# A change to a kernel

A Trainium2 kernel in raw Bass. Each change is traced through the code before it is run; then its result is given, and at the end why.

## The inputs

From the reference program:

~~~python
D_MODEL = 1024
BATCH = 1
SEQ = 512
DEPTH = 1
MIX_WIDTH = D_MODEL
CONV_WIDTH = MIX_WIDTH // 2
CONV_GROUPS = 8
CONV_K = 3
RET_WIDTH = MIX_WIDTH - CONV_WIDTH
RET_HEADS = 4
RET_HEAD_DIM = RET_WIDTH // RET_HEADS
RET_CHUNK = 128
ROPE_BASE = 10000.0
D_FF = 4 * D_MODEL
NORM_EPS = 1e-6
IN_COLS = 3 * CONV_WIDTH + 4 * RET_WIDTH
HEAD_DIM = 64
N_FOX_HEADS = 8
N_DSA_HEADS = 8
N_IDX_HEADS = 4
IDX_DIM = 64
TOPK_MAX = 256
Q_BLOCK = 128
N_BUCKETS = 32
MAX_DISTANCE = 128
D_FF_2 = 4 * D_MODEL
EPS = 1e-6
FOX_W = N_FOX_HEADS * HEAD_DIM
DSA_W = N_DSA_HEADS * HEAD_DIM
SPLIT_SIZES = [
    FOX_W, FOX_W, FOX_W,
    N_FOX_HEADS,
    DSA_W, DSA_W, DSA_W,
    N_IDX_HEADS * IDX_DIM,
    IDX_DIM,
    N_IDX_HEADS,
    D_MODEL, D_MODEL,
]
D_IN = int(sum(SPLIT_SIZES))
SPLIT_POINTS = [int(v) for v in np.cumsum(SPLIT_SIZES)[:-1]]
_drawn_inputs = setup_inputs
def setup_inputs(seed=0):
    out = dict(first_inputs(seed))
    for name, value in second_inputs(seed + 1).items():
        if name != "x":
            out[name + "_2"] = value
    return out
def setup_inputs(seed=0):
    import zlib
    import numpy as np
    out = dict(_drawn_inputs(seed))
    spreads = {}
    factors = {'ret_norm_g': 2.887,
     'g_norm1_2': 5.156,
     'b_forget_2': 7.234,
     'g_norm2_2': 3.928,
     'g_final_2': 2.906}
    for name, (base, spread) in spreads.items():
        noise = np.random.default_rng([zlib.crc32(name.encode()), seed]).standard_normal(out[name].shape)
        drawn = base * np.exp(spread * noise) if base else spread * noise
        out[name] = __import__('jax').numpy.asarray(drawn.astype(out[name].dtype))
    for name, factor in factors.items():
        out[name] = (out[name] * factor).astype(out[name].dtype)
    return out
~~~

## The kernel

This version passes the check below. Parts that the changes do not touch are left out, as marked.

~~~python
from contextlib import ExitStack
import concourse.bass as bass
import numpy as np
from concourse import mybir
F32 = mybir.dt.float32
F32R = mybir.dt.float32r
BF16 = mybir.dt.bfloat16
ALU = mybir.AluOpType
ACT = mybir.ActivationFunctionType
P = 128
T = 512
NT = T // P
D = 1024
KC = D // P
QW = D // 2
NQ = QW // P
DFF = 4 * D
NF = DFF // D
HEADS = 8
HD = 64
IDX_HEADS = 4
TOPK = min(256, T // 4)
EPS = 1e-6
SLOTS = 4
AHEAD = 2
BUCKETS = 32
NREL = T + P
MASKED = -3.0e38
TAKEN = -3.4e38
SA, SB, TR, OU = 4, 5, 6, 7
TURNS = (TR, 3)
W1_CB, W1_CC, W1_CH, W1_RQ, W1_RK, W1_RV, W1_RG = [n * QW for n in range(7)]
SPLITS = [QW] * 3 + [HEADS] + [QW] * 3 + [IDX_HEADS * HD, HD, IDX_HEADS, D, D]
(W2_FQ, W2_FK, W2_FV, W2_F, W2_DQ, W2_DK, W2_DV, W2_QI, W2_KI, W2_WI, W2_GF, W2_GD) = [
    sum(SPLITS[:n]) for n in range(12)]
# ... lines 36 to 38 left out
VAT = {}
_n = 0
for _name, _rows in VECS:
    VAT[_name] = _n
    _n += _rows
NVEC = _n
# ... lines 45 to 51 left out
TAT = {}
# ... lines 53 to 68 left out
    half = P // 2
# ... lines 70 to 78 left out
def selection_plan(shares):
    rounds = [(i, n) for i in range(1, NT) for n in range(TOPK // 8)]
    total = sum(i + 1.5 for i, _ in rounds)
    plan, done, part, upto = [[] for _ in shares], 0.0, 0, shares[0]
    for i, n in rounds:
        while part < len(shares) - 1 and done / total * sum(shares) >= upto:
            part += 1
            upto += shares[part]
        plan[part].append((i, n))
        done += i + 1.5
    return plan
# ... lines 90 to 93 left out
def wait(eng, sem, n):
    if not isinstance(n, int) or n > 0:
        eng.wait_ge(sem, n)
class Stage:
    def __init__(self, before, n, k, dmas=()):
        self.base = [b + (before.n if before and s < before.k else 0)
                     for s, b in enumerate(before.base if before else [1] * SLOTS)]
        self.raws = [b + (16 * before.n * before.dmas[s] if before and s < before.k else 0)
                     for s, b in enumerate(before.raws if before else [0] * SLOTS)]
        self.n, self.k = n, k
        self.dmas = list(dmas) or [1] * SLOTS
    def turn(self, s, i):
        return self.base[s] + i
    def landed(self, s, i):
        return self.raws[s] + 16 * self.dmas[s] * (i + 1)
def build(nc, tab, x, norm1_g, w_in, conv_w, conv_norm_g, ret_norm_g, w_out, norm2_g, w_up, w_down,
          final_norm_g, c_2, w_ada_2, b_ada_2, g_norm1_2, w_in_2, b_forget_2, rel_bias_2,
          w_branch_fox_2, w_branch_dsa_2, w_out_2, g_norm2_2, w_mlp1_2, w_mlp2_2, g_final_2, out):
    ds = bass.ds
    rows = {"norm1_g": norm1_g, "conv_w": conv_w, "conv_norm_g": conv_norm_g, "ret_norm_g": ret_norm_g,
            "norm2_g": norm2_g, "final_norm_g": final_norm_g, "c_2": c_2, "g_norm1_2": g_norm1_2,
            "g_norm2_2": g_norm2_2, "g_final_2": g_final_2, "b_ada_2": b_ada_2}
    st_ret = Stage(None, NQ, 4)
    st_conv = Stage(st_ret, NQ, 3)
# ... lines 118 to 124 stand in the diff
    bias_rows = nc.dram_tensor("bias_rows", [HEADS, P, NREL], F32).ap()
    forget_rows = nc.dram_tensor("forget_rows", [HEADS, T], F32).ap()
    ctx = ExitStack()
    with ctx:
        def sb(name, shape, dt=F32, where=ctx):
            return where.enter_context(nc.sbuf_tensor(name, shape, dt))
        sems = {}
        def sem(name):
            if name not in sems:
                sems[name] = ctx.enter_context(nc.semaphore(name))
# ... lines 135 to 141 stand in the diff
        ident = small[:, TAT["ident"]:TAT["ident"] + P]
        group64 = small[:, TAT["group64"]:TAT["group64"] + P]
        identb, causalb = sb("identb", [P, P], BF16), sb("causalb", [P, P], BF16)
        ones = sb("ones", [P, P])
        epsc, spare = sb("epsc", [P, 1]), sb("spare", [P, 1])
        vec = sb("vec", [P, NVEC])
        ada = sb("ada", [P, 6 * KC])
        gain1, gain2 = sb("gain1", [P, KC]), sb("gain2", [P, KC])
        gsq = sb("gsq", [P, KC])
# ... lines 151 to 154 left out
        top8 = sb("top8", [P, 8])
# ... lines 156 to 158 left out
        one = ExitStack()
# ... lines 160 to 174 left out
        prod, ycv = sb("prod", [P, T + 2], where=mix), sb("ycv", [P, T], where=mix)
        r1 = sb("r1", [P, T], where=mix)
        ccs, r1sq = vf, qf
        mix.close()
        adaw = sb("adaw", [P, 2, 6 * D // 4], where=one)
        gones = sb("gones", [P, P], where=one)
        one.close()
        pre = ExitStack()
        vrow = sb("vrow", [NVEC, P], where=pre)
        oneh = sb("oneh", [BUCKETS, NREL], where=pre)
        rbias = sb("rbias", [BUCKETS, HEADS], where=pre)
# ... lines 186 to 197 stand in the diff
        fw = sb("fw", [P, T], where=index)
        index.close()
        prob = sb("prob", [P, 2, T], where=two)
        probt = sb("probt", [P, NT, T], where=two)
        two.close()
        last = ExitStack()
        otok = sb("otok", [P, NT, D], where=last)
        last.close()
        ps = ctx.enter_context(nc.psum_tensor("ps", [P, 8, T], F32))
        raw_ready = [sem(f"raw_ready{s}") for s in range(SLOTS)]
        hi_ready = [sem(f"hi_ready{s}") for s in range(SLOTS)]
        lo_ready = [sem(f"lo_ready{s}") for s in range(SLOTS)]
        used = [sem(f"used{s}") for s in range(SLOTS)]
        bank_free = [sem(f"bank_free{s}") for s in range(SLOTS)]
        block = ctx.enter_context(nc.Block())
        @block.sync
        def _(sp):
            def load(st, s, i, *pairs):
                if st.raws[s] == 0:
                    sp.wait_ge(sem("x_in0"), 16)
                else:
                    sp.wait_ge(raw_ready[s], st.raws[s])
                wait(sp, lo_ready[s], st.turn(s, i))
                dst = raw[:, s, :].rearrange("p (k m) -> p k m", k=KC)
                for cut, src in pairs:
                    sp.dma_start(cut(dst), src).then_inc(raw_ready[s], 16)
            def whole(dst):
                return dst
            def cols(w, at, n=P):
                return w.rearrange("(k p) n -> p k n", p=P)[:, :, ds(at, n)]
# ... lines 228 to 263 left out
            def mlp(st, up, down, with_ada):
                with sp.Fori(0, NF) as q:
                    for d in range(2):
                        with sp.Fori(0, 2) as i:
                            for s in range(4):
                                if d == 0:
                                    src = cols(up, q * D + i * 4 * P + s * P)
                                else:
                                    src = down.rearrange("(q k p) n -> q p k n", q=NF, p=P)[
# ... lines 273 to 275 left out
                                if with_ada and s % 2:
                                    b = s // 2
                                    sp.wait_ge(sem(f"ada_used{b}"), q * 4 + 2 * d + i + 1)
                                    sp.wait_ge(sem("mix_done"), 1)
                                    src = w_ada_2.rearrange("(q k p) n -> q k p n", q=NF, p=P)[
# ... lines 281 to 283 left out
            mlp(st_mlp, w_up, w_down, True)
            load(st_idx, 0, 0, (whole, cols(w_in_2, W2_QI)))
            load(st_idx, 1, 0, (whole, cols(w_in_2, W2_QI + P)))
            load(st_idx, 2, 0, (lambda d: d[:, :, 0:HD], cols(w_in_2, W2_KI, HD)),
                 (lambda d: d[:, :, HD:HD + HEADS], cols(w_in_2, W2_F, HEADS)),
# ... lines 289 to 310 stand in the diff
                     (lambda d: d[:, NQ:KC, :], cols(w_branch_dsa_2, m * P)))
            with sp.Fori(0, KC // 4) as i:
                for s in range(4):
                    load(st_out2, s, i, (whole, cols(w_out_2, i * 4 * P + s * P)))
            mlp(st_mlp2, w_mlp1_2, w_mlp2_2, False)
            for i in range(NT):
                sp.wait_ge(sem("otok0"), i + 1)
                sp.wait_ge(sem("otok1"), i + 1)
                sp.dma_start(out[0, i * P:(i + 1) * P, :], otok[:, i, :]).then_inc(sem("out"), 16)
            sp.wait_ge(sem("out"), 16 * NT)
        @block.gpsimd
        def _(pool):
            for s in range(SLOTS):
                pool.sem_inc(lo_ready[s], 1)
            pool.memset(ones[:], 1.0).then_inc(sem("const"), 1)
            pool.memset(epsc[:], EPS).then_inc(sem("const"), 1)
            def lo(st, s, i):
# ... lines 328 to 334 stand in the diff
                else:
                    with pool.Fori(0, st.n) as i:
                        for s in range(st.k):
                            lo(st, s, i)
        @block.tensor
        def _(pe):
            def unit(st, s, i, r_hi, r_lo, chunk_ready=None, part=(0, KC), cols=P, ks=range(KC), bank=None,
                     opens=True, closes=True):
                bank = s if bank is None else bank
                if opens:
                    pe.wait_ge(lo_ready[s], st.turn(s, i) + 1)
                    wait(pe, bank_free[s], st.turn(s, i))
                last = None
                for k in ks[part[0]:part[1]]:
                    if chunk_ready:
                        chunk_ready(k)
                    c = slice(k * P, k * P + cols)
                    for w, r in ((w_hi, r_hi), (w_hi, r_lo), (w_lo, r_hi)):
                        last = pe.matmul(ps[0:cols, bank, :], w[:, s, c], r[:, k, :],
                                         start=(k == ks[0] and w is w_hi and r is r_hi),
                                         stop=(k == ks[-1] and w is w_lo))
                if closes:
                    last.then_inc(used[s], 1)
# ... lines 358 to 399 left out
            def turn_v(src, dst_sem):
                for i in range(NT):
                    last = pe.transpose(ps[:, TR, i * P:(i + 1) * P], src[:, i * P:(i + 1) * P], ident)
                last.then_inc(sem(dst_sem), 1)
# ... lines 404 to 500 left out
            def ada_columns(m0, m1, done):
                for m in range(m0, m1):
                    last = pe.matmul(ps[:, SB, m:m + 1], acc[:, m * P:(m + 1) * P], ones[:, 0:1], start=True, stop=True)
# ... lines 504 to 519 left out
            def turn_wi():
                pe.wait_ge(sem("fw_ready"), 1)
                for i in range(NT):
                    last = pe.transpose(ps[:, TR, i * 64:i * 64 + 32 + IDX_HEADS],
                                        fw[0:32 + IDX_HEADS, i * P:(i + 1) * P],
                                        ident[0:32 + IDX_HEADS, 0:32 + IDX_HEADS])
                last.then_inc(sem("wi_turned"), 1)
            def idx_scores(n):
# ... lines 528 to 531 left out
                if n >= 2:
                    pe.wait_ge(sem("relu_ready"), n - 1)
                b = HD * (h % 2)
                pe.matmul(ps[:, SA + n % 2, 0:(i + 1) * P], qi[b:b + HD, h // 2, i * P:(i + 1) * P],
# ... lines 536 to 550 stand in the diff
                else:
# ... lines 552 to 582 stand in the diff
                    t_step(p, 2 * a + 1)
# ... lines 584 to 622 stand in the diff
                for b, k0 in ((2, 0), (SA, NQ)):
                    for k in range(k0, k0 + NQ):
                        pe.wait_ge(sem("att_y"), k + 1)
                        c = slice(k * P, (k + 1) * P)
                        for w, r in ((w_hi, y_hi), (w_hi, y_lo), (w_lo, y_hi)):
                            last = pe.matmul(ps[:, b, :], w[:, 2, c], r[:, k, :],
# ... lines 629 to 635 stand in the diff
                unit(st_bra, 1, m, u_hi, u_lo)
                branch(m)
            two_units(st_out2, 0, m_hi, m_lo, lambda k: pe.wait_ge(sem("m_ready"), k + 1))
            for s in range(2, 4):
                unit(st_out2, s, 0, m_hi, m_lo)
# ... lines 641 to 651 left out
            for s in range(4):
                unit(st_mlp2, s, NF * 4 - 1, y_hi, y_lo)
                pe.wait_ge(sem("x_gained"), s + 1)
                for i in range(NT):
                    last = turn_out(s, i)
# ... lines 657 to 666 left out
            for i in range(NT):
                last = pe.matmul(ps[:, 3, i:i + 1], nsq[:, (KC - 1) % 2, i * P:(i + 1) * P], ones[:, 0:1],
# ... lines 669 to 678 left out
        def _(act):
            def ahead(st, s, i):
                t = s + AHEAD
                if t >= st.k:
                    t, i = t - st.k, i + 1
                act.wait_ge(raw_ready[t], st.landed(t, i))
                wait(act, used[t], st.turn(t, i))
                act.activation(w_hi[:, t, :], raw[:, t, :], ACT.Copy).then_inc(hi_ready[t], 1)
# ... lines 687 to 875 left out
            act.sem_inc(bank_free[2], 1)
            for s in range(3):
                act.wait_ge(bank_free[s], st_idx.turn(s, 0) + 1)
                act.sem_inc(sem("qi_ready"), 1)
            act.wait_ge(sem("fgate_abs"), 1)
            act.activation(nt[0:HEADS, 1, :], nt[0:HEADS, 1, :], ACT.Exp, scale=-1.0).then_inc(sem("fgate_exp"), 1)
# ... lines 882 to 884 left out
            def relu(n):
                i = n // IDX_HEADS + 1
                if n == 0:
                    act.wait_ge(sem("x_final"), KC)
                act.wait_ge(sem("idx_s"), n + 1)
                if n >= 2:
# ... lines 891 to 954 stand in the diff
                act.activation(nsq[:, s, :], ps[:, s, :], ACT.Sigmoid).then_inc(sem("gate_ready"), 1)
                act.wait_ge(sem("gate_ready"), 2 * m + s + 1)
                act.sem_inc(bank_free[s], 1)
            def m_round(m):
# ... lines 959 to 970 stand in the diff
            ahead(st_bra, 2, 0)
            m_round(0)
            with act.Fori(1, KC) as m:
                ahead(st_bra, 0, m)
                gate(0, m)
                ahead(st_bra, 1, m)
# ... lines 977 to 995 left out
        def _(dve):
# ... lines 997 to 1012 left out
            def norm(name, gain, shift):
# ... lines 1014 to 1033 left out
                for m in range(KC):
# ... lines 1035 to 1039 left out
                    else:
                        dve.wait_ge(sem("norm_shift"), m + 1)
                        dve.scalar_tensor_tensor(nt[:, m % 3, :], xres[:, m, :], gain(m), nsq[:, m % 2, :],
                                                 ALU.mult, ALU.add).then_inc(sem("norm_t"), 1)
# ... lines 1044 to 1046 left out
            def col(name):
                return lambda m: vec[:, VAT[name] + m:VAT[name] + m + 1]
            for s in range(SLOTS):
                dve.sem_inc(bank_free[s], 1)
            for b in range(2):
                dve.sem_inc(sem(f"ada_used{b}"), 1)
            dve.sem_inc(sem("acc_done"), 1)
# ... lines 1054 to 1060 stand in the diff
            def gained_lo(name, m, at):
                dve.wait_ge(sem("norm_hi"), before(name) + m + 1)
                dve.scalar_tensor_tensor(u_lo[:, m, :], xres[:, m, :], col(at)(m), u_hi[:, m, :],
                                         ALU.mult, ALU.subtract).then_inc(sem("norm_u"), 1)
# ... lines 1065 to 1074 left out
            dve.reciprocal(r1[:], r1[:]).then_inc(sem("norm_rinv"), 1)
# ... lines 1076 to 1153 left out
            def conv(j):
# ... lines 1155 to 1164 left out
                dve.wait_ge(used[2], st_conv.turn(2, j) + 1)
                dve.tensor_tensor(ycv[:], ps[:, 2, :], ycv[:], ALU.mult).then_inc(bank_free[2], 1)
                dve.wait_ge(bank_free[2], st_conv.turn(2, j) + 1)
                dve.tensor_tensor(ycv[:], ycv[:], r1[:], ALU.mult).then_inc(sem("ycv_done"), 1)
            def conv_norm(p):
# ... lines 1170 to 1172 left out
                dve.scalar_tensor_tensor(nt[:, 0, :], ycv[:], vec[:, ds(VAT["conv_norm_g"] + p, 1)], sg[:],
                                         ALU.mult, ALU.mult).then_inc(sem("conv_t"), 1)
                dve.wait_ge(sem("conv_hi"), p + 1)
                dve.tensor_tensor(y_lo[:, ds(p, 1), :], nt[:, 0:1, :], y_hi[:, ds(p, 1), :], ALU.subtract
# ... lines 1177 to 1188 stand in the diff
                conv_norm(j - 1)
                conv(j)
            conv_norm(NQ - 1)
            dve.wait_ge(sem("ycv_ready"), NQ)
            dve.sem_inc(sem("mix_done"), 1)
            def add(st, n, s, i, m, scale, done):
                dve.wait_ge(used[s], st.turn(s, n) + 1)
                dve.wait_ge(bank_free[s], st.turn(s, n))
                dve.scalar_tensor_tensor(xres[:, ds(m, 1), :], ps[:, s:s + 1, :], scale, xres[:, ds(m, 1), :],
                                         ALU.mult, ALU.add).then_inc(sem(done), 1)
                dve.wait_ge(sem(done), i + 1)
                dve.sem_inc(bank_free[s], 1)
# ... lines 1201 to 1234 left out
                    dve.tensor_tensor(gain1[:], gain1[:], vec[:, VAT["final_norm_g"]:VAT["final_norm_g"] + KC],
                                      ALU.mult).then_inc(sem("gains"), 1)
            def mlp(st, name, scale, with_ada, next_norm, factor=None):
# ... lines 1238 to 1290 left out
                with dve.Fori(first, NF - 1) as q:
                    up(q)
                    with dve.Fori(0, 2) as i:
                        down(q, i)
                up(NF - 1)
                clear_total(next_norm)
                for i in range(2):
# ... lines 1298 to 1305 stand in the diff
            norm("n3", lambda m: gain1[:, m:m + 1], shift=0)
            modulation(1)
# ... lines 1308 to 1315 left out
            dve.wait_ge(sem("masks"), 2)
            dve.tensor_copy(sel[:, 0, 0:P], causalb[:]).then_inc(sem("sel_ready"), 1)
# ... lines 1318 to 1320 left out
            dve.tensor_scalar(nt[0:HEADS, 1, :], f, bfor[:, 0:1], None, ALU.add).then_inc(sem("fgate_z"), 1)
            dve.tensor_scalar(nt[0:HEADS, 2, :], f, bfor[:, 0:1], 0.0, ALU.add, ALU.min).then_inc(sem("fgate_z"), 1)
            dve.wait_ge(sem("fgate_z"), 2)
            dve.scalar_tensor_tensor(nt[0:HEADS, 1, :], nt[0:HEADS, 2, :], -2.0, nt[0:HEADS, 1, :],
                                     ALU.mult, ALU.add).then_inc(sem("fgate_abs"), 1)
            dve.memset(nrs[0:HEADS, :], 1.0).then_inc(sem("fgate_abs"), 1)
            dve.wait_ge(sem("wi_turned"), 1)
            for i in range(NT):
                last = dve.tensor_scalar(wtok[:, IDX_HEADS * i:IDX_HEADS * (i + 1)],
                                         ps[:, TR, i * 64 + 32:i * 64 + 32 + IDX_HEADS], IDX_HEADS ** -0.5, None, ALU.mult)
            last.then_inc(sem("wtok_ready"), 1)
# ... lines 1332 to 1336 left out
            dve.tensor_tensor_scan(nt[0:HEADS, 0, :], nrs[0:HEADS, :], nt[0:HEADS, 2, :], 0.0, ALU.mult, ALU.add
                                   ).then_inc(sem("fgate_log"), 1)
            dve.wait_ge(sem("fgate_log"), 2)
# ... lines 1340 to 1348 stand in the diff
                if h == 0:
                    dve.tensor_scalar(wk, nsq[:, n % 2, 0:keys], w, 0.0, ALU.mult, ALU.add).then_inc(sem("idx_acc"), 1)
                else:
                    dve.wait_ge(sem("idx_acc"), n)
                    dve.scalar_tensor_tensor(wk, nsq[:, n % 2, 0:keys], w, wk, ALU.mult, ALU.add
                                             ).then_inc(sem("idx_acc"), 1)
                if h == IDX_HEADS - 1:
# ... lines 1356 to 1370 stand in the diff
                dve.wait_ge(sem("att_exp"), 8 * p + n + 1)
                dve.reciprocal(rinv[:, n:n + 1], rowsum[:, n:n + 1]).then_inc(sem("att_rinv"), 1)
# ... lines 1373 to 1431 stand in the diff
                dve.tensor_tensor(nt[:, 0, :], ps[:, 2, :], nsq[:, 0, :], ALU.mult).then_inc(sem("gated"), 1)
                dve.tensor_tensor(nt[:, 1, :], ps[:, SA, :], nsq[:, 1, :], ALU.mult).then_inc(sem("gated"), 1)
                dve.wait_ge(sem("gated"), 2 * m + 2)
                dve.sem_inc(bank_free[2], 1)
                dve.tensor_tensor(nt[:, 2, :], nt[:, 0, :], nt[:, 1, :], ALU.add).then_inc(sem("merged"), 1)
# ... lines 1437 to 1469 left out
~~~

## The check

Each version is built for the chip and then run in the instruction-level simulator with its race detector on. The run must end, and the outputs must be finite and agree with the reference within bounds. A version can fail by a data race, a semaphore race, a deadlock, NaN or inf, wrong values, a read of memory that it has not written, or a refusal by the build. The simulator fills memory that was never written with NaN and refuses most reads of bytes that still belong to an earlier tile.

## Change 1, to the kernel above

~~~diff
--- before.py
+++ after.py
@@ -118,7 +118,8 @@
     st_out = Stage(st_conv, KC // 4, 4)
     st_mlp = Stage(st_out, NF * 4, 4)
     st_idx = Stage(st_mlp, 1, 3, [1, 1, 3])
-    st_att = Stage(st_idx, 2 * NQ, 3)
+    st_val = Stage(st_idx, 2, 4)
+    st_att = Stage(st_val, 2 * NQ, 2)
     st_bra = Stage(st_att, KC, 3, [1, 1, 2, 1])
     st_out2 = Stage(st_bra, KC // 4, 4)
     st_mlp2 = Stage(st_out2, NF * 4, 4)
@@ -135,7 +136,12 @@
             return sems[name]
         xres = sb("xres", [P, KC, T])
         u_hi, u_lo = sb("u_hi", [P, KC, T], F32R), sb("u_lo", [P, KC, T], F32R)
-        y_hi, y_lo = sb("y_hi", [P, KC, T], F32R), sb("y_lo", [P, KC, T], F32R)
+        y_hi = sb("y_hi", [P, KC, T], F32R)
+        scores = ExitStack()
+        sb("y_lo_front", [P, NQ, T], where=scores)
+        work = sb("work", [P, NT - 1, T], where=scores)
+        scores.close()
+        y_lo = sb("y_lo", [P, KC, T], F32R)
         raw = sb("raw", [P, SLOTS, KC * P])
         w_hi, w_lo = sb("w_hi", [P, SLOTS, KC * P], F32R), sb("w_lo", [P, SLOTS, KC * P], F32R)
         small = sb("small", [P, SMALL])
@@ -186,12 +192,12 @@
         pre.close()
         two = ExitStack()
         merge = ExitStack()
-        ftab, btab = sb("ftab", [P, HEADS, T], where=merge), sb("btab", [P, HEADS, T], where=merge)
+        vtoks = sb("vtoks", [P, 2, NT, QW], where=merge)
+        q_up, q_dn = sb("q_up", [P, 4, T], F32R, where=merge), sb("q_dn", [P, 4, T], F32R, where=merge)
         merge.close()
         m_hi, m_lo = sb("m_hi", [P, KC, T], F32R, where=two), sb("m_lo", [P, KC, T], F32R, where=two)
-        qa, ka = sb("qa", [P, T], where=two), sb("ka", [P, T], where=two)
-        va, vatok = sb("va", [P, T], where=two), sb("vatok", [P, NT, P], where=two)
-        work = sb("work", [P, NT - 1, T], where=two)
+        k_both = sb("k_both", [P, 4, T], F32R, where=two)
+        tab2 = sb("tab2", [P, 4, T], where=two)
         sel = sb("sel", [P, NT, T], BF16, where=two)
         index = ExitStack()
         qi, ki = sb("qi", [P, 2, T], where=index), sb("ki", [P, T], where=index)
@@ -289,22 +295,35 @@
                  (lambda d: d[:, :, HD + 32:HD + 32 + IDX_HEADS], cols(w_in_2, W2_WI, IDX_HEADS)))
             sp.wait_ge(sem("ada_sum"), 2)
             sp.wait_ge(sem("brow_out"), 16 * NQ)
-            sp.dma_start(btab[:], bass.AP(bias_rows.tensor, P - 1, [[NREL - 1, P], [P * NREL, HEADS], [1, T]])
-                         ).then_inc(sem("btab_in"), 16)
-            def att_loads(g, at3, n, slots=range(3)):
-                for s in slots:
-                    load(st_att, s, n, (whole, cols(w_in_2, at3[s] + g * P)))
-            att_loads(0, (W2_FV, W2_FQ, W2_FK), 0)
-            att_loads(1, (W2_FV, W2_FQ, W2_FK), 1, (0, 1))
+            def value_loads(r, at):
+                for s in range(SLOTS):
+                    load(st_val, s, r, (lambda d: d.rearrange("p k m -> p (k m)").rearrange("p (k m) -> p k m", k=2),
+                                        w_in_2.rearrange("(k p) n -> p k n", p=P)[:, 2 * s:2 * s + 2, at:at + QW]))
+            def att_loads(g):
+                at_q, at_k = (W2_FQ, W2_FK) if g < NQ else (W2_DQ, W2_DK)
+                load(st_att, 0, g, (whole, cols(w_in_2, at_q + g % NQ * P)))
+                load(st_att, 1, g, (whole, cols(w_in_2, at_k + g % NQ * P)))
+            def tab_load(p):
+                if p >= 2:
+                    sp.wait_ge(sem("att_logit"), 8 * (p - 1))
+                dst = tab2[:, 2 * (p % 2):2 * (p % 2) + 2, :]
+                if p < NQ:
+                    src = bass.AP(forget_rows.tensor, 2 * p * T, [[0, P], [T, 2], [1, T]])
+                else:
+                    src = bass.AP(bias_rows.tensor, P - 1 + 2 * (p - NQ) * P * NREL,
+                                  [[NREL - 1, P], [P * NREL, 2], [1, T]])
+                sp.dma_start(dst, src).then_inc(sem("tab_in"), 16)
+            value_loads(0, W2_FV)
+            value_loads(1, W2_DV)
+            att_loads(0)
             sp.wait_ge(sem("forget_out"), 16)
-            sp.dma_start(ftab[:], bass.AP(forget_rows.tensor, 0, [[0, P], [T, HEADS], [1, T]])
-                         ).then_inc(sem("ftab_in"), 16)
-            att_loads(1, (W2_FV, W2_FQ, W2_FK), 1, (2,))
-            with sp.Fori(2, NQ) as g:
-                att_loads(g, (W2_FV, W2_FQ, W2_FK), g)
-            with sp.Fori(0, NQ) as g:
-                att_loads(g, (W2_DV, W2_DQ, W2_DK), NQ + g)
-            with sp.Fori(0, KC) as m:
+            tab_load(0)
+            tab_load(1)
+            for g in range(1, 2 * NQ):
+                att_loads(g)
+                if g >= 2:
+                    tab_load(g)
+            for m in range(KC):
                 load(st_bra, 0, m, (whole, cols(w_in_2, W2_GF + m * P)))
                 load(st_bra, 1, m, (whole, cols(w_in_2, W2_GD + m * P)))
                 load(st_bra, 2, m, (lambda d: d[:, 0:NQ, :], cols(w_branch_fox_2, m * P)),
@@ -328,7 +347,7 @@
                 pool.wait_ge(hi_ready[s], st.turn(s, i) + 1)
                 pool.tensor_tensor(w_lo[:, s, :], raw[:, s, :], w_hi[:, s, :], ALU.subtract
                                    ).then_inc(lo_ready[s], 1)
-            for st in (st_ret, st_conv, st_out, st_mlp, st_idx, st_att, st_bra, st_out2, st_mlp2):
+            for st in (st_ret, st_conv, st_out, st_mlp, st_idx, st_val, st_att, st_bra, st_out2, st_mlp2):
                 if st.n == 1:
                     for s in range(st.k):
                         lo(st, s, 0)
@@ -536,15 +555,16 @@
                           ki[b:b + HD, 0:(i + 1) * P], start=True, stop=True).then_inc(sem("idx_s"), 1)
             def s_step(p, n, dsa):
                 i, hh = n // 2, n % 2
-                b = HD * hh
                 if n == 0:
-                    pe.wait_ge(sem("att_qk"), 2 * p + 2)
+                    pe.wait_ge(sem("q_ready"), 2 * p + 3)
+                    pe.wait_ge(sem("k_ready"), 2 * p + 2)
                 if n >= 2:
                     pe.wait_ge(sem("att_logit"), 8 * p + n - 1)
                 keys = (i + 1) * P
-                bank = SA + n % 2
-                pe.matmul(ps[:, bank, 0:keys], qa[b:b + HD, i * P:(i + 1) * P], ka[b:b + HD, 0:keys],
-                          start=True, stop=False)
+                bank, at = SA + hh, 2 * (p % 2) + hh
+                q = slice(i * P, (i + 1) * P)
+                pe.matmul(ps[:, bank, 0:keys], q_up[:, at, q], k_both[:, at, 0:keys], start=True, stop=False)
+                pe.matmul(ps[:, bank, 0:keys], q_dn[:, at, q], k_both[:, at, 0:keys], start=False, stop=False)
                 if dsa:
                     pe.wait_ge(sem("sel_ready"), i + 1)
                     last = pe.matmul(ps[:, bank, 0:keys], identb[:], sel[:, i, 0:keys], start=False, stop=True)
@@ -552,31 +572,33 @@
                     last = pe.matmul(ps[:, bank, keys - P:keys], identb[:], causalb[:], start=False, stop=True)
                 last.then_inc(sem("att_s"), 1)
             def t_step(p, n):
-                i = n // 2
+                i, hh = n // 2, n % 2
                 pe.wait_ge(sem("att_prob"), 8 * p + n + 1)
-                if n == 0:
-                    pe.wait_ge(sem("vatok_ready"), p + 1)
-                elif n >= 2:
-                    pe.wait_ge(sem("att_probt"), 8 * p + n - 1)
+                wait(pe, sem(f"probt_ready{hh}"), NT * p + i)
                 for j in range(i + 1):
-                    last = pe.transpose(ps[:, TURNS[n % 2], j * P:(j + 1) * P], prob[:, n % 2, j * P:(j + 1) * P], ident)
+                    last = pe.transpose(ps[:, TURNS[hh], j * P:(j + 1) * P], prob[:, hh, j * P:(j + 1) * P], ident)
                 last.then_inc(sem("att_t"), 1)
             def pv(p, i):
-                pe.wait_ge(sem("att_probt"), 8 * p + 2 * i + 2)
+                pe.wait_ge(sem("probt_ready0"), NT * p + i + 1)
+                pe.wait_ge(sem("probt_ready1"), NT * p + i + 1)
+                if i == 0:
+                    wait(pe, sem("att_y"), p)
                 for j in range(i + 1):
                     for hh in range(2):
                         b = HD * hh
-                        last = pe.matmul(ps[b:b + HD, OU, i * P:(i + 1) * P], vatok[:, j, b:b + HD],
+                        last = pe.matmul(ps[b:b + HD, OU, i * P:(i + 1) * P],
+                                         vtoks[:, p // NQ, j, p % NQ * P + b:p % NQ * P + b + HD],
                                          probt[:, 2 * (i % 2) + hh, j * P:(j + 1) * P], start=(j == 0), stop=(j == i))
                 last.then_inc(sem("att_o"), 1)
-            def att(st, units, p, dsa):
-                def half():
-                    if units:
-                        units.pop(0)()
-                half()
+            def att(pieces, p, dsa):
+                def piece():
+                    pieces.pop(0)()
+                piece()
+                if p > 0:
+                    pv(p - 1, NT - 1)
                 s_step(p, 0, dsa)
                 s_step(p, 1, dsa)
-                half()
+                piece()
                 for a in range(3):
                     t_step(p, 2 * a)
                     s_step(p, 2 * a + 2, dsa)
@@ -584,39 +606,57 @@
                     s_step(p, 2 * a + 3, dsa)
                     if a >= 1:
                         pv(p, a - 1)
-                    half()
+                    piece()
                 t_step(p, 6)
                 t_step(p, 7)
                 pv(p, 2)
-                half()
-                pv(p, 3)
-            def halves(st, g, n=3):
-                def one_half(s, h):
-                    return lambda: unit(st, s, g, u_hi, u_lo, part=(h * KC // 2, (h + 1) * KC // 2),
-                                        opens=(h == 0), closes=(h == 1))
-                return [one_half(s, h) for s in range(n) for h in range(2)]
-            def turn_va(g):
-                pe.wait_ge(sem("va_ready"), g + 1)
-                turn_v(va, "va_turned")
+                piece()
+            def thirds(st, g):
+                def one(s, k0, k1):
+                    return lambda: unit(st, s, g, u_hi, u_lo, part=(k0, k1), opens=(k0 == 0), closes=(k1 == KC))
+                return [one(s, k0, k1) for s in range(2) for k0, k1 in ((0, 3), (3, 6), (6, KC))]
+            def value_slot(r, s, between=None):
+                pe.wait_ge(lo_ready[s], st_val.turn(s, r) + 1)
+                if s == 0:
+                    for i in range(NT):
+                        pe.wait_ge(bank_free[i], st_val.turn(i, r))
+                def block(kk, i):
+                    k = 2 * s + kk
+                    t, c = slice(i * P, (i + 1) * P), slice(kk * QW, (kk + 1) * QW)
+                    for u, w in ((u_hi, w_hi), (u_hi, w_lo), (u_lo, w_hi)):
+                        last = pe.matmul(ps[:, i, :], u[:, k, t], w[:, s, c],
+                                         start=(k == 0 and u is u_hi and w is w_hi), stop=(k == KC - 1 and u is u_lo))
+                    return last
+                if s < SLOTS - 1:
+                    for kk in range(2):
+                        for i in range(NT):
+                            last = block(kk, i)
+                        if kk == 1:
+                            last.then_inc(used[s], 1)
+                        if between:
+                            between()
+                else:
+                    for i in range(NT):
+                        block(0, i)
+                        block(1, i).then_inc((sem("values"), used[s])[i == NT - 1], 1)
+                        if between and i % 2:
+                            between()
             n = 0
-            for a, half in enumerate(halves(st_att, 0)):
-                half()
-                if a == 0:
-                    turn_wi()
+            def two_scores():
+                nonlocal n
                 for _ in range(2):
                     idx_scores(n)
                     n += 1
-            pe.wait_ge(sem("wtok_ready"), 1)
-            turn_va(0)
-            pe.wait_ge(sem("relu_ready"), NT * (NT - 1))
-            with pe.Fori(1, NQ) as g:
-                att(st_att, halves(st_att, g), g - 1, False)
-                turn_va(g)
-            att(st_att, halves(st_att, NQ), NQ - 1, False)
-            turn_va(NQ)
-            with pe.Fori(NQ + 1, 2 * NQ) as g:
-                att(st_att, halves(st_att, g), g - 1, True)
-                turn_va(g)
+            value_slot(0, 0)
+            turn_wi()
+            for s in range(1, SLOTS):
+                value_slot(0, s, two_scores)
+            for s in range(SLOTS):
+                value_slot(1, s)
+            for s in range(2):
+                unit(st_att, s, 0, u_hi, u_lo)
+            for g in range(1, 2 * NQ):
+                att(thirds(st_att, g), g - 1, g > NQ)
             def branch(m):
                 pe.wait_ge(lo_ready[2], st_bra.turn(2, m) + 1)
                 wait(pe, bank_free[2], st_bra.turn(2, m))
@@ -629,7 +669,8 @@
                                              start=(k == k0 and w is w_hi and r is y_hi),
                                              stop=(k == k0 + NQ - 1 and w is w_lo))
                 last.then_inc(used[2], 1)
-            att(st_bra, halves(st_bra, 0, 2), 2 * NQ - 1, True)
+            att(thirds(st_bra, 0), 2 * NQ - 1, True)
+            pv(2 * NQ - 1, NT - 1)
             branch(0)
             with pe.Fori(1, KC) as m:
                 unit(st_bra, 0, m, u_hi, u_lo)
@@ -891,64 +932,86 @@
                     act.wait_ge(sem("idx_acc"), n - 1)
                 act.activation(nsq[:, n % 2, 0:(i + 1) * P], ps[:, SA + n % 2, 0:(i + 1) * P], ACT.Relu,
                                scale=HD ** -0.5).then_inc(sem("relu_ready"), 1)
-            def va_evac(g):
-                act.wait_ge(used[0], st_att.turn(0, g) + 1)
-                wait(act, sem("va_turned"), g)
-                act.activation(va[:], ps[:, 0, :], ACT.Copy).then_inc(sem("va_ready"), 1)
-                act.wait_ge(sem("va_ready"), g + 1)
-                act.sem_inc(bank_free[0], 1)
-            def qk_evac(s, g):
-                act.wait_ge(used[s], st_att.turn(s, g) + 1)
-                wait(act, sem("att_s"), 8 * g)
-                act.activation((qa, ka)[s - 1][:], ps[:, s, :], ACT.Copy).then_inc(sem("att_qk"), 1)
-                act.wait_ge(sem("att_qk"), 2 * g + s)
-                act.sem_inc(bank_free[s], 1)
-            def vatok_evac(g):
-                act.wait_ge(sem("va_turned"), g + 1)
-                act.activation(vatok[:].rearrange("p a b -> p (a b)"), ps[:, TR, :], ACT.Copy
-                               ).then_inc(sem("vatok_ready"), 1)
+            def value_evac(r):
+                for i in range(NT):
+                    if i < NT - 1:
+                        act.wait_ge(sem("values"), (NT - 1) * r + i + 1)
+                    else:
+                        act.wait_ge(used[SLOTS - 1], st_val.turn(SLOTS - 1, r) + 1)
+                    act.activation(vtoks[:, r, i, :], ps[:, i, :], ACT.Copy).then_inc(bank_free[i], 1)
+            def q_hi(g, dup):
+                at = 2 * (g % 2)
+                if not dup:
+                    act.wait_ge(used[0], st_att.turn(0, g) + 1)
+                    act.activation(q_up[0:HD, at, :], ps[0:HD, 0, :], ACT.Copy).then_inc(sem("q_hi"), 1)
+                    act.activation(q_up[HD:P, at + 1, :], ps[HD:P, 0, :], ACT.Copy).then_inc(sem("q_hi"), 1)
+                else:
+                    act.activation(q_up[HD:P, at, :], ps[0:HD, 0, :], ACT.Copy).then_inc(sem("q_hi"), 1)
+                    act.activation(q_up[0:HD, at + 1, :], ps[HD:P, 0, :], ACT.Copy).then_inc(sem("q_hi"), 1)
+            def k_hi(g):
+                at = 2 * (g % 2)
+                act.wait_ge(used[1], st_att.turn(1, g) + 1)
+                act.activation(k_both[0:HD, at, :], ps[0:HD, 1, :], ACT.Copy).then_inc(sem("k_hi"), 1)
+                act.activation(k_both[HD:P, at + 1, :], ps[HD:P, 1, :], ACT.Copy).then_inc(sem("k_hi"), 1)
             def exps(p, a):
                 for n in (2 * a, 2 * a + 1):
                     keys = (n // 2 + 1) * P
                     act.wait_ge(sem("att_logit"), 8 * p + n + 1)
                     act.activation(prob[:, n % 2, 0:keys], prob[:, n % 2, 0:keys], ACT.Exp, bias=mneg[:, n:n + 1],
                                    scale=-1.0, accum_out=rowsum[:, n:n + 1]).then_inc(sem("att_exp"), 1)
+            def turned_odd(p, i):
+                keys = (i + 1) * P
+                act.wait_ge(sem("att_t"), 8 * p + 2 * i + 2)
+                wait(act, sem("att_o"), NT * p + i - 1)
+                act.activation(probt[:, 2 * (i % 2) + 1, 0:keys], ps[:, TURNS[1], 0:keys], ACT.Copy
+                               ).then_inc(sem("probt_ready1"), 1)
             def y_evac(p):
                 act.wait_ge(sem("att_o"), NT * p + NT)
                 act.activation(y_hi[:, ds(p, 1), :], ps[:, OU:OU + 1, :], ACT.Copy).then_inc(sem("att_hi"), 1)
             n = 0
-            for s in range(3):
-                ahead(st_att, s, 0)
+            def four_relus():
+                nonlocal n
                 for _ in range(4):
                     relu(n)
                     n += 1
                     if n == 2:
                         act.wait_ge(sem("forget_ready"), 1)
                         act.dma_start(forget_rows, nt[0:HEADS, 1, :]).then_inc(sem("forget_out"), 16)
-                if s == 0:
-                    va_evac(0)
-                else:
-                    qk_evac(s, 0)
-            vatok_evac(0)
-            def att_group(g):
+            ahead(st_val, 0, 0)
+            ahead(st_val, 1, 0)
+            four_relus()
+            ahead(st_val, 2, 0)
+            four_relus()
+            ahead(st_val, 3, 0)
+            four_relus()
+            ahead(st_val, 0, 1)
+            value_evac(0)
+            ahead(st_val, 1, 1)
+            ahead(st_val, 2, 1)
+            ahead(st_val, 3, 1)
+            value_evac(1)
+            q_hi(0, False)
+            q_hi(0, True)
+            ahead(st_att, 0, 0)
+            k_hi(0)
+            ahead(st_att, 1, 0)
+            for g in range(1, 2 * NQ):
                 p = g - 1
+                if p > 0:
+                    y_evac(p - 1)
+                exps(p, 0)
+                exps(p, 1)
+                turned_odd(p, 0)
+                exps(p, 2)
+                turned_odd(p, 1)
+                q_hi(g, False)
+                q_hi(g, True)
+                exps(p, 3)
+                turned_odd(p, 2)
                 ahead(st_att, 0, g)
-                exps(p, 0)
-                va_evac(g)
-                exps(p, 1)
+                turned_odd(p, 3)
+                k_hi(g)
                 ahead(st_att, 1, g)
-                exps(p, 2)
-                exps(p, 3)
-                ahead(st_att, 2, g)
-                qk_evac(1, g)
-                qk_evac(2, g)
-                y_evac(p)
-                vatok_evac(g)
-            with act.Fori(1, NQ) as g:
-                att_group(g)
-            att_group(NQ)
-            with act.Fori(NQ + 1, 2 * NQ) as g:
-                att_group(g)
             def gate(s, m):
                 act.wait_ge(used[s], st_bra.turn(s, m) + 1)
                 wait(act, sem("merged"), m)
@@ -959,12 +1022,17 @@
                 act.wait_ge(sem("merged"), m + 1)
                 act.activation(m_hi[:, ds(m, 1), :], nt[:, 2:3, :], ACT.Copy).then_inc(sem("m_hi"), 1)
             p = 2 * NQ - 1
+            y_evac(p - 1)
             exps(p, 0)
             ahead(st_bra, 0, 0)
             exps(p, 1)
+            turned_odd(p, 0)
             exps(p, 2)
+            turned_odd(p, 1)
+            exps(p, 3)
+            turned_odd(p, 2)
             ahead(st_bra, 1, 0)
-            exps(p, 3)
+            turned_odd(p, 3)
             y_evac(p)
             gate(0, 0)
             gate(1, 0)
@@ -1054,7 +1122,7 @@
             dve.wait_ge(sem("small_in"), 16)
             dve.tensor_copy(identb[:], ident).then_inc(sem("masks"), 1)
             dve.tensor_copy(causalb[:], small[:, TAT["causal"]:TAT["causal"] + P]).then_inc(sem("masks"), 1)
-            dve.memset(prod[:, 0:2], 0.0).then_inc(sem("prod_zero"), 1)
+            dve.memset(prod[:, 0:2], 0.0).then_inc(sem("masks"), 1)
             dve.wait_ge(sem("gain_turned"), 1)
             dve.tensor_copy(vec[:, 0:KC], ps[:, KC - 1, 0:KC]).then_inc(sem("gain_ready"), 1)
             dve.wait_ge(sem("gain_ready"), 1)
@@ -1177,12 +1245,12 @@
                                   ).then_inc(sem("ycv_ready"), 1)
             ret_decay(NQ - 1)
             dve.wait_ge(sem("vf_turned"), NQ)
-            dve.tensor_tensor(r1sq[:], r1[:], r1[:], ALU.mult).then_inc(sem("r1sq"), 1)
-            dve.wait_ge(sem("r1sq"), 1)
+            dve.tensor_tensor(r1sq[:], r1[:], r1[:], ALU.mult).then_inc(sem("squares"), 1)
+            dve.wait_ge(sem("squares"), 1)
             conv_in(0)
             ret_norm(NQ - 1)
             ret_lo(NQ - 1)
-            dve.wait_ge(sem("prod_zero"), 1)
+            dve.wait_ge(sem("masks"), 3)
             conv(0)
             with dve.Fori(1, NQ) as j:
                 conv_in(j)
@@ -1298,8 +1366,8 @@
                     down(NF - 1, i, True)
             dve.wait_ge(sem("brow_out"), 16 * NQ)
             dve.tensor_tensor(gsq[:], vec[:, VAT["final_norm_g"]:VAT["final_norm_g"] + KC],
-                              vec[:, VAT["final_norm_g"]:VAT["final_norm_g"] + KC], ALU.mult).then_inc(sem("gsq"), 1)
-            dve.wait_ge(sem("gsq"), 1)
+                              vec[:, VAT["final_norm_g"]:VAT["final_norm_g"] + KC], ALU.mult).then_inc(sem("squares"), 1)
+            dve.wait_ge(sem("squares"), 2)
             dve.tensor_scalar(gones[:], ones[:], gsq[:, KC - 1:KC], None, ALU.mult).then_inc(sem("gones"), 1)
             mlp(st_mlp, "mlp", None, True, "n3", factor=nrs)
             dve.wait_ge(sem("gains"), 2)
@@ -1340,9 +1408,27 @@
             dve.tensor_scalar(nt[0:HEADS, 1, :], nt[0:HEADS, 0, :], -(HD ** 0.5), None, ALU.mult
                               ).then_inc(sem("forget_ready"), 1)
             dve.wait_ge(sem("wtok_ready"), 1)
+            dve.memset(q_dn[HD:P, 0:4:2, :].bitcast(F32), 0.0)
+            dve.memset(q_dn[0:HD, 1:4:2, :].bitcast(F32), 0.0).then_inc(sem("q_ready"), 1)
+            plan = selection_plan((5.5, 5.5, 5.5, 5.5, 78) + (1,) * 16)
+            def rounds(part):
+                for i, n in plan[part]:
+                    if n == 0:
+                        dve.wait_ge(sem("iscore"), i)
+                    wk = work[:, i - 1, 0:(i + 1) * P]
+                    r = (TOPK // 8) * (i - 1) + n
+                    dve.max(top8[:], wk).then_inc(sem("selection"), 1)
+                    dve.wait_ge(sem("selection"), 2 * r + 1)
+                    dve.match_replace(wk, top8[:], wk, TAKEN).then_inc(sem("selection"), 1)
+                    dve.wait_ge(sem("selection"), 2 * r + 2)
+                    if n == TOPK // 8 - 1:
+                        dve.tensor_scalar(sel[:, i, 0:(i + 1) * P], wk, 0.5 * (MASKED + TAKEN), MASKED,
+                                          ALU.is_gt, ALU.mult).then_inc(sem("sel_ready"), 1)
             for n in range(IDX_HEADS * (NT - 1)):
                 i, h = n // IDX_HEADS + 1, n % IDX_HEADS
                 keys = (i + 1) * P
+                if n >= IDX_HEADS and n % 2 == 0:
+                    rounds((n - IDX_HEADS) // 2)
                 w = wtok[:, IDX_HEADS * i + h:IDX_HEADS * i + h + 1]
                 dve.wait_ge(sem("relu_ready"), n + 1)
                 wk = work[:, i - 1, 0:keys]
@@ -1356,15 +1442,21 @@
                     dve.wait_ge(sem("idx_acc"), n + 1)
                     d = work[:, i - 1, keys - P:keys]
                     dve.tensor_tensor(d, d, causalb[:], ALU.add).then_inc(sem("iscore"), 1)
-            def logits(p, n, tab_at):
+            def logits(p, n):
                 keys = (n // 2 + 1) * P
+                if n == 0:
+                    dve.wait_ge(sem("tab_in"), 16 * (p + 1))
                 dve.wait_ge(sem("att_s"), 8 * p + n + 1)
                 if n >= 2:
                     dve.wait_ge(sem("att_t"), 8 * p + n - 1)
                 else:
                     wait(dve, sem("att_t"), 8 * p)
+                if p < NQ:
+                    tab = tab2[:, 2 * (p % 2) + n % 2, 0:keys]
+                else:
+                    tab = tab2[:, 2 * (p % 2) + n % 2, T - keys:T]
                 dve.tensor_tensor_reduce(prob[:, n % 2, 0:keys], ps[:, SA + n % 2, 0:keys],
-                                         tab_at(p, n % 2, keys), -(HD ** -0.5), -MASKED, ALU.add, ALU.min,
+                                         tab, -(HD ** -0.5), -MASKED, ALU.add, ALU.min,
                                          mneg[:, n:n + 1]).then_inc(sem("att_logit"), 1)
             def weights(p, n):
                 keys = (n // 2 + 1) * P
@@ -1373,59 +1465,58 @@
                 dve.wait_ge(sem("att_rinv"), 8 * p + n + 1)
                 dve.tensor_scalar(prob[:, n % 2, 0:keys], prob[:, n % 2, 0:keys], rinv[:, n:n + 1], None, ALU.mult
                                   ).then_inc(sem("att_prob"), 1)
-            def turned(p, n):
-                i, keys = n // 2, (n // 2 + 1) * P
-                dve.wait_ge(sem("att_t"), 8 * p + n + 1)
-                if n % 2 == 0:
-                    wait(dve, sem("att_o"), NT * p + i - 1)
-                dve.tensor_copy(probt[:, 2 * (i % 2) + n % 2, 0:keys], ps[:, TURNS[n % 2], 0:keys]
-                                ).then_inc(sem("att_probt"), 1)
+            def turned_even(p, i):
+                keys = (i + 1) * P
+                dve.wait_ge(sem("att_t"), 8 * p + 2 * i + 1)
+                wait(dve, sem("att_o"), NT * p + i - 1)
+                dve.tensor_copy(probt[:, 2 * (i % 2), 0:keys], ps[:, TURNS[0], 0:keys]
+                                ).then_inc(sem("probt_ready0"), 1)
             def y_lows(p):
                 dve.wait_ge(sem("att_hi"), p + 1)
                 dve.tensor_tensor(y_lo[:, ds(p, 1), :], ps[:, OU:OU + 1, :], y_hi[:, ds(p, 1), :], ALU.subtract
                                   ).then_inc(sem("att_y"), 1)
-            def fox_tab(p, hh, keys):
-                return ftab[:, 2 * p + hh, 0:keys]
-            def dsa_tab(p, hh, keys):
-                return btab[:, 2 * (p - NQ) + hh, T - keys:T]
-            plan = selection_plan((0, 2, 0, 2, 0, 1, 0, 2, 4) * NQ)
-            def rounds(part):
-                for i, n in plan[part]:
-                    wk = work[:, i - 1, 0:(i + 1) * P]
-                    r = (TOPK // 8) * (i - 1) + n
-                    dve.max(top8[:], wk).then_inc(sem("selection"), 1)
-                    dve.wait_ge(sem("selection"), 2 * r + 1)
-                    dve.match_replace(wk, top8[:], wk, TAKEN).then_inc(sem("selection"), 1)
-                    dve.wait_ge(sem("selection"), 2 * r + 2)
-                    if n == TOPK // 8 - 1:
-                        dve.tensor_scalar(sel[:, i, 0:(i + 1) * P], wk, 0.5 * (MASKED + TAKEN), MASKED,
-                                          ALU.is_gt, ALU.mult).then_inc(sem("sel_ready"), 1)
-            def att(p, tab_at, select=False):
+            def q_lows(g):
+                at = 2 * (g % 2)
+                dve.wait_ge(sem("q_hi"), 4 * g + 4)
+                dve.tensor_tensor(q_dn[0:HD, at, :], ps[0:HD, 0, :], q_up[0:HD, at, :], ALU.subtract
+                                  ).then_inc(sem("q_ready"), 1)
+                dve.tensor_tensor(q_dn[HD:P, at + 1, :], ps[HD:P, 0, :], q_up[HD:P, at + 1, :], ALU.subtract
+                                  ).then_inc(sem("q_ready"), 1)
+                dve.wait_ge(sem("q_ready"), 2 * g + 3)
+                dve.sem_inc(bank_free[0], 1)
+            def k_lows(g):
+                at = 2 * (g % 2)
+                dve.wait_ge(sem("k_hi"), 2 * g + 2)
+                dve.tensor_tensor(k_both[HD:P, at, :], ps[0:HD, 1, :], k_both[0:HD, at, :], ALU.subtract
+                                  ).then_inc(sem("k_ready"), 1)
+                dve.tensor_tensor(k_both[0:HD, at + 1, :], ps[HD:P, 1, :], k_both[HD:P, at + 1, :], ALU.subtract
+                                  ).then_inc(sem("k_ready"), 1)
+                dve.wait_ge(sem("k_ready"), 2 * g + 2)
+                dve.sem_inc(bank_free[1], 1)
+            def att(p):
+                g = p + 1
                 for a in range(4):
+                    logits(p, 2 * a)
                     if a > 0:
-                        turned(p, 2 * a - 2)
-                    logits(p, 2 * a, tab_at)
-                    if a > 0:
-                        turned(p, 2 * a - 1)
-                    logits(p, 2 * a + 1, tab_at)
-                    if select:
-                        rounds(9 * p + 2 * a)
+                        turned_even(p, a - 1)
+                    logits(p, 2 * a + 1)
+                    if a == 0 and p > 0:
+                        y_lows(p - 1)
+                    if a == 3 and g < 2 * NQ:
+                        q_lows(g)
+                    if p < NQ:
+                        rounds(5 + 4 * p + a)
                     weights(p, 2 * a)
                     weights(p, 2 * a + 1)
-                    if select:
-                        rounds(9 * p + 2 * a + 1)
-                turned(p, 6)
-                turned(p, 7)
-                if select:
-                    rounds(9 * p + 8)
-                y_lows(p)
-            dve.wait_ge(sem("iscore"), NT - 1)
-            dve.wait_ge(sem("ftab_in"), 16)
-            for p in range(NQ):
-                att(p, fox_tab, True)
-            dve.wait_ge(sem("btab_in"), 16)
-            for p in range(NQ, 2 * NQ):
-                att(p, dsa_tab)
+                turned_even(p, 3)
+                if g < 2 * NQ:
+                    k_lows(g)
+            rounds(4)
+            q_lows(0)
+            k_lows(0)
+            for p in range(2 * NQ):
+                att(p)
+            y_lows(2 * NQ - 1)
             def merge_branches(m):
                 dve.wait_ge(used[2], st_bra.turn(2, m) + 1)
                 dve.wait_ge(sem("gate_ready"), 2 * m + 2)
~~~

### Trace

1. Hunks in order.
- Stages: `st_val` (n=2, k=4) goes in; `st_att` drops to k=2.
- Buffers: `work` becomes an alias of `y_lo` rows 4 to 6; `vtoks`, `q_up` and `q_dn` replace `ftab` and `btab`; `k_both` and `tab2` replace `qa`, `ka`, `va`, `vatok` and the old `work`.
- SP: `value_loads`, `att_loads` and `tab_load`, the last on the single semaphore `tab_in`; the branch loads are unrolled.
- Pool: its stage list gains `st_val`.
- PE: split q/k scores, `probt_ready0/1`, `value_slot` on banks 0 to 3, `thirds`.
- ACT: `value_evac`, `q_hi`, `k_hi`, `turned_odd`.
- DVE: `masks` reaches 3, `squares` replaces two semaphores, selection rounds move, `q_lows`, `k_lows`, `turned_even`.

2. Stage arithmetic. `ahead(st_val, 2, 1)` gives t=4, so slot 0 and i=2, and `turn(0, 2)` equals `st_att.base[0]`. With k=2, `ahead(st_att, 0, g)` gives slot 0, turn g+1; at g=7 it is `st_bra` slot 0, turn 0, and its landed value is `st_bra.raws[0] + 16`. Slots 2 and 3 skip `st_att` in `base` and in `raws`, and no `st_att` DMA touches them. The counts agree.

3. Space. `vtoks` 16 KiB, `q_up` 8 and `q_dn` 8 make the 32 KiB that `ftab` and `btab` had, under `m_hi` and `m_lo`. `k_both` and `tab2` take 16 KiB where 14 stood. Growth is 2 KiB per partition; the total cannot be formed from the printed lines.

4. Does the `work` alias hurt? Rows 4 to 6 of `y_lo` are next written by `y_lows(4)`, inside DVE `att(5)`. The shares sum to 116 against a total of 168. Parts 0 to 3 hold 4, 3, 3, 3 rounds of i=1. Part 4 holds the rest of i=1, all of i=2 and 11 rounds of i=3. The last five rounds fall in parts 5, 8, 11, 14, 17. `rounds(5 + 4 * p + a)` for p<4 reaches part 20, so selection ends in `att(3)`, and `y_lows(4)` first waits for `att_hi` 5, which follows later DVE work. `rounds(0)` runs at n=4, after `iscore` became 1 at n=3. Rows are written before they are read.

5. Value pass. Bank i holds token block i; k runs 0 to 7 as 2s+kk; start is set only on k=0's first product. `values` counts three per r; the fourth block uses `used[3]`. `two_scores` is called 2+2+2 times, which makes 12 scores. `value_slot(1, 0)` waits for `bank_free[0..3]`, raised by `value_evac(0)`. ACT's last relus need only slot 3 of r=0, whose `ahead` came earlier. No cycle.

6. Score algebra. Head 0 has `q_up` = (hi, hi), `k_both` = (hi, lo), `q_dn` = (lo, 0). The sum is hi·hi + hi·lo + lo·hi. Head 1 mirrors it, and the zero halves come from the two memsets. `q_ready` is 1 + 2(g+1), so `2 * p + 3` is exact; `k_ready` 2p+2 as well. In each DVE subtract both inputs start at the same partition.

7. Does PE overwrite banks still being read? The removed `relu_ready` wait is replaced by `q_ready` 3, which follows `q_hi(0)`, issued on ACT after every relu. For p>0, `q_lows(p)` is issued after `logits(p-1, 7)`, so banks 4 and 5 are free. Bank 3 passes from `value_evac(1)` to `t_step(0, 1)` through `att_prob`, which needs exps later on ACT. `pv(p, 0)` waits for `att_y` p before rewriting bank 7. Ordered.

8. Attention cycle for p=0. `t_step(0,3)` needs `probt_ready1` 1, from `turned_odd(0,0)` after `exps(0,1)`. That needs logits 2 and 3, which need `att_t` 1 and 2, already issued. `q_lows(1)` at a=3 needs `q_hi(1)`, placed before `exps(0,3)`. `pv(0,3)` runs in the next call, after piece 0, and `y_evac(0)` heads ACT's next trip. At p=7 the branch units and the final `pv` follow the same order. It advances.

9. `masks` 3 and `squares` 1, 2 are raised and waited for by DVE in order in the printed lines. Any use of the old names in left-out lines is not visible.

10. `tab_in`. SP issues `tab_load(0)` and `tab_load(1)` back to back; the guard `if p >= 2` puts no wait between them. Each ends in `.then_inc(sem("tab_in"), 16)`. DVE `logits(0, 0)` waits `sem("tab_in"), 16 * (p + 1)`, which is 16. Can the second DMA meet part of that 16? The Trainium skill's DMA page says a DMA's 16 comes from engines that finish independently, and that with two DMAs in flight on one semaphore a wait for the first multiple can pass before the first has landed; it asks for one semaphore per in-flight slot.

11. Does something else order them? The one SP queue does not: the same page says completion is not FIFO per issuing engine. The `att_logit` wait starts only at p=2, asking for 8, after the wait for 16 has been used. So neither of these orders `tab_load(1)` against the wait for 16. By contrast `load` holds a new DMA until `raw_ready` and `lo_ready` prove the earlier one on that slot landed, and several DMAs of one load are waited for as a whole.

12. Consequence, if nothing else orders them: the wait for 16 could be met by increments from either DMA, and `tab2[:, 0:2, :]` could be read while `tab_load(0)` still writes it. The values would probably be right on a schedule that lands them in order, but the race detector looks at order.

13. Weighing: stages, banks, selection, aliasing and deadlock close on printed lines. What stays open is `tab_in`, shared by two transfers in flight with a wait for the first one's count. The forecast is a semaphore race at DVE's first `tab_in` wait. The remaining doubt is whether the detector takes DMAs of one queue as ordered.

Verdict before the run: it fails with a semaphore race (chance of passing: 29 in 100).

### Result

The version passed the check. It also gave the right result on a Trainium2 chip.

## Why change 1 passed

A near version deadlocked:

~~~text
DeadlockException: Deadlock detected!
simulate(): machine quiescent with 49 timeline(s) still parked — deadlock:
  core 0 I-3010: parked on SemWait { wait: SyncWait { sync_type: semaphore, id: 116, ant_name: Some("bank_free0"), wait_mode: sem_ge_imm, wait_value: Some(31), wait_reg: None }, receive_overhead_ns: 29 }
  core 0 I-428: parked on SemWait { wait: SyncWait { sync_type: semaphore, id: 138, ant_name: Some("att_logit"), wait_mode: sem_ge_imm, wait_value: Some(8), wait_reg: None }, receive_overhead_ns: 0 }
[cut]
~~~

From that version to this one:

~~~diff
--- before.py
+++ after.py
@@ -324,5 +324,5 @@
                 if g >= 2:
                     tab_load(g)
-            with sp.Fori(0, KC) as m:
+            for m in range(KC):
                 load(st_bra, 0, m, (whole, cols(w_in_2, W2_GF + m * P)))
                 load(st_bra, 1, m, (whole, cols(w_in_2, W2_GD + m * P)))
@@ -1428,6 +1428,6 @@
                 i, h = n // IDX_HEADS + 1, n % IDX_HEADS
                 keys = (i + 1) * P
-                if n > IDX_HEADS and n % 2 == 0:
-                    rounds((n - IDX_HEADS) // 2 - 1)
+                if n >= IDX_HEADS and n % 2 == 0:
+                    rounds((n - IDX_HEADS) // 2)
                 w = wtok[:, IDX_HEADS * i + h:IDX_HEADS * i + h + 1]
                 dve.wait_ge(sem("relu_ready"), n + 1)
~~~

The fragile place is how the selection rounds are split between `rounds` calls. The waits use the absolute count `2 * r + 1`, so every part must be called, in order. With `TOPK` 128 there are 48 rounds. Parts 0 to 3 hold 4, 3, 3 and 3 of them. The passing line `rounds((n - IDX_HEADS) // 2)`, under `n >= IDX_HEADS`, calls parts 0, 1, 2, 3 at n = 4, 6, 8, 10. `rounds(4)` and `rounds(5 + 4 * p + a)` take the rest.

The near version calls parts 0, 1, 2 at n = 6, 8, 10 and never part 3. Ten rounds leave `selection` at 20. In `rounds(4)` the first `dve.max` makes it 21, while the wait asks for 27 (r = 13). DVE stops before `q_lows(0)`. That is the step that would raise `bank_free0` from 30 to 31, the value I-3010 waits for: likely PE's `unit` for `st_att`, slot 0, turn 1. No logits run, so `att_logit` never reaches 8, the guard of `tab_load(2)` (likely I-428). The DVE wait is not in the printed part of the message. The other differing line, SP's loop over `m` for the branch loads, comes after `tab_load(2)`, which SP cannot pass here, so it plays no part in this deadlock. The deciding rule comes from the code: a wait on a count needs all its increments.

The trace in hindsight. Steps 10 to 12 are where the forecast went wrong. They read the issue order correctly: `tab_load(0)` and `tab_load(1)` go out back to back on one semaphore, and the Trainium skill's DMA page warns against waiting for the first one's count while both are in flight. The unchecked assumption was that nothing ahead of DVE's wait shows both loads landed: `k_lows(0)` comes first and waits for `k_hi(0)`, which ACT issues only after `ahead(st_att, 0, 0)` has waited for the slot 0 DMA of `att_loads(1)`, and SP issues that DMA behind both. The checker reported nothing, and no printed line shows how it treats partial increments across two DMAs of one queue (step 13 names this as its doubt). The 30 rounds of `rounds(4)` stand before `logits(0, 0)` on DVE, but they do not order the two loads, and one right chip run does not refute the page.

Step 4 counted the parts correctly but, of the calls for parts 0 to 4, listed only the one at n = 4. It never checked that n = 6, 8, 10 and `rounds(4)` cover parts 1 to 4, which the printed `if n >= IDX_HEADS and n % 2 == 0:` shows. Step 8 called the handoff free of cycles without tying `q_lows(0)` to that coverage. The other recounted numbers hold.

To carry over. When work is divided into parts and each wait uses an absolute count, list every call's part index and check that all parts are called once and in order. Keep a skill page's hazard separate from a forecast of what the checker reports.
